# A change to a kernel

A Trainium2 kernel in raw Bass. Each change is traced through the code before it is run; then its result is given, and at the end why.

## The inputs

From the reference program:

~~~python
D_MODEL = 1024
BATCH = 1
SEQ = 256
DEPTH = 1
HEAD_DIM = 64
ROT_DIM = HEAD_DIM // 4
ROPE_THETA = 500000.0
NORM_EPS = 1e-6
NEG_INF = -1e30
BIG = 1e30
A_HEADS = 8
A_BLOCK = 256
A_TOPK = 3
A_QBLOCK = 64
B_HEADS = 8
B_KV_HEADS = 2
B_GROUP = B_HEADS // B_KV_HEADS
CMP_LEN = 32
CMP_STRIDE = 16
CMP_HIDDEN = 256
SLC_BLOCK = 64
SLC_TOPN = 16
WINDOW = 512
B_QBLOCK = 64
PEER_HEADS = 8
PEER_NKEYS = 128
PEER_N = PEER_NKEYS * PEER_NKEYS
PEER_QDIM = 256
PEER_HALF = PEER_QDIM // 2
PEER_TOPK = 16
PEER_CHUNK = 128
A_WIDTH = A_HEADS * HEAD_DIM
B_WIDTH = B_HEADS * HEAD_DIM
B_KV_WIDTH = B_KV_HEADS * HEAD_DIM
N_BRANCH = 2
IN_COLS = 3 * A_WIDTH + B_WIDTH + 6 * B_KV_WIDTH + 3 * B_HEADS + N_BRANCH * D_MODEL
DEPTH_2 = 2
CHUNK = 64
MEM_LEN = 256
SGU_BLOCK = 128
A_GROUPS = 4
A_WIDTH_2 = D_MODEL // 2
A_GROUP_DIM = A_WIDTH_2 // A_GROUPS
POOL_WINDOWS = (2, 4, 8, 16)
B_WIDTH_2 = D_MODEL // 2
B_GROUP_DIM = B_WIDTH_2 // len(POOL_WINDOWS)
C_WIDTH = D_MODEL
CONV_K = 3
def setup_inputs(seed=0):
    out = dict(first_inputs(seed))
    for name, value in second_inputs(seed + 1).items():
        if name != "x":
            out[name + "_2"] = value
    return out
def setup_inputs(seed=0):
    import zlib
    import numpy as np
    out = dict(_drawn_inputs(seed))
    spreads = {}
    factors = {'b_merge': 3.157,
     'a_q_g': 4.745,
     'a_k_g': 4.021,
     'b_q_g': 4.045,
     'b_kc_g': 6.275,
     'b_ks_g': 5.648,
     'b_kw_g': 5.597,
     'cmp_pos_k': 4.902,
     'cmp_k_b1': 8.0,
     'cmp_k_b2': 8.0,
     'cmp_v_b1': 5.91,
     'cmp_v_b2': 3.634,
     'sgu_ln_g_2': 7.22,
     'sgu_ln_b_2': 25.642,
     'sgu_b_2': 3.167,
     'ffn_conv_b_2': 8.0,
     'pool_scale_2': 3.466}
    for name, (base, spread) in spreads.items():
        noise = np.random.default_rng([zlib.crc32(name.encode()), seed]).standard_normal(out[name].shape)
        drawn = base * np.exp(spread * noise) if base else spread * noise
        out[name] = __import__('jax').numpy.asarray(drawn.astype(out[name].dtype))
    for name, factor in factors.items():
        out[name] = (out[name] * factor).astype(out[name].dtype)
    return out
~~~

## The kernel

This version passes the check below. Parts that the changes do not touch are left out, as marked.

~~~python
from contextlib import ExitStack
import numpy as np
import concourse.bass as bass
from concourse import mybir
F32 = mybir.dt.float32
F16 = mybir.dt.float16
U32 = mybir.dt.uint32
ALU = mybir.AluOpType
ACT = mybir.ActivationFunctionType
AXX = mybir.AxisListType.X
P = 128
D = 1024
KT = D // P
T = 256
TT = T // P
NEG = -1e30
NORM_EPS = 1e-6
LN_EPS = 1e-5
ALPHA = 4.0 ** 0.25
SLOT = 2048
RING = 4
HEAD = 64
ROT = 16
QSCALE = HEAD ** -0.5
PAIRS = 4
QK_COLS = 28 * HEAD
V_A = QK_COLS
V_B = V_A + 512
PROJ = V_B + 256
NCMP, CMP_LEN, CMP_STRIDE = 15, 32, 16
CJ = CMP_LEN // 2
EXPERT_BLOCKS = 128
HALF_BLOCKS = EXPERT_BLOCKS // 2
SPARSE_A = 64
SPARSE_B = 40
SETS_B = P // SPARSE_B
SPARSE = SPARSE_A + SPARSE_B
DENSE = T - SPARSE
GROUP = 8
GROUPS = DENSE // GROUP
PAIRS_HALF = 64
PAIRS_B = -(-P // SETS_B)
CHUNKS = PAIRS_HALF + PAIRS_B
PH_LATE = 4
DOTS_HEAD = 4
DOTS_EARLY = DOTS_HEAD * PH_LATE
DOTS_SCORES = (5, 5, 5, 4, 4)
DOTS_GATES = DOTS_EARLY + sum(DOTS_SCORES)
DOTS_SUMS = (4, 4, 4, 4, 3)
DOTS_PICK = 3
DOTS_FIRST = 76
TURNS_UP = 116
TURNS_DOWN = 164
GATES_AT = 22
WEIGH_AT = 8
WEIGH_GROUP = 7
LAST_ADDS = 16
ROWS = 7
U_FIRST = 96
def u_fetch(m):
    return m if m < U_FIRST else m + PAIRS_HALF
def v_fetch(m):
    return m + U_FIRST if m < PAIRS_HALF else m + CHUNKS
TOPK = 16
PH = 8
GSCALE = 4096.0
FT = 22
FT_TAIL = 4
FT_PAIRS = FT // 2 - FT_TAIL
FT_TILED = 3
C_TILED = 3
C_SEVEN = 12 - C_TILED
FT_SEVEN = FT - FT_TILED
def up_bank(j):
    return 4 + 2 * (j % 2) if j < FT_TILED + 2 else 2 * (j % 2)
def turn_banks(n, i):
    if n < 2:
        return ((0, 1), (2, 3))[i] if n == 0 else ((4, 5), (0, 1))[i]
    return (0, 1) if i == 0 else (4, 5)
def conv_bank(n):
    return 1 + n
def c_bank(s):
    return 6 - 2 * s if s < 2 else 2 * (s % 2)
XH = 4
XSCALE = 256.0 ** -0.5
K0_FIRST = 2
KV_EARLY = K0_FIRST + 4
SECTIONS = [("k0a", K0_FIRST), ("proj", 10), ("bc", 1), ("mgate_a", 4), ("cmp", 4), ("mgate_b", 4),
            ("v0", 4), ("merge", 4), ("w_out", 4), ("peer_q", 8), ("k1", 4), ("v1", 4),
            ("k0b", 4 - K0_FIRST),
            ("peer_u", HALF_BLOCKS), ("peer_v", HALF_BLOCKS),
            ("ab_pool", 2), ("ab_v", 2), ("ab_out", 4),
            ("q0", 4), ("o0", 4), ("ffn0", 33),
            ("c_in", 12), ("c_out", 4),
            ("q1", 4), ("o1", 4), ("ffn1", 33)]
START, SLOTS = {}, 0
for _name, _n in SECTIONS:
    START[_name] = SLOTS
    SLOTS += _n
SMALL = {}
_at = 0
for _name, _n in [("ident", P), ("causal", 2 * P), ("cmp_mask", TT * HEAD), ("any_cmp", TT),
# ... lines 103 to 105 left out
                  ("ffn_conv", 2 * FT * 4), ("c_conv", KT * 3), ("fold", HEAD), ("fold_b", SPARSE_B)]:
# ... lines 107 to 113 left out
for _name, _n in [("sgu_w", 4 * P), ("pool_w", 4 * P), ("sgu_ln", 1024), ("inv_count", 4 * T),
                  ("ln", 6 * 2 * D)]:
# ... lines 116 to 128 left out
    def link(self, ins):
        self.inc(ins)
        self.eng.wait_ge(self.sem, self.n + self.more)
def build(nc, streams, small_d, first_d, second_d, mem_d, x_d, u_rows, v_rows, held_d, kv_scratch, out_d):
    ctx = ExitStack()
    with ctx:
# ... lines 135 to 139 left out
        xres = sb("xres", [P, TT, D])
# ... lines 141 to 144 left out
        stat = sb("stat", [P, 96])
        exps = sb("minus_half", [P, 16])
        mark_cell = sb("mark_cell", [P, 1])
        sel16 = sb("sel16", [P, 4, DENSE], F16)
        e1 = sb("e1", [P, 2, 2, GROUP, HEAD], F16)
        e2 = sb("e2", [P, 2, GROUP, P], F16)
        e_same = sb("e_same", [P, 2, GROUP, HEAD], F16)
# ... lines 152 to 154 left out
        H_WORDS = EXPERT_BLOCKS * DENSE
        ARENA = H_WORDS + (ROWS + 4) * D + KT * T + KT * T
        arena = sb("arena", [P, ARENA])
        ps = ctx.enter_context(nc.psum_tensor("ps", [P, 8, 512], F32))
# ... lines 159 to 162 left out
        class Area:
            at = 0
            def take(self, n):
                a, self.at = self.at, self.at + n
                assert self.at <= ARENA, self.at
# ... lines 168 to 178 left out
        xn = a1.take(TT * D).rearrange("p (i n) -> p i n", i=TT)
        mark = a1.at
        qkv = a1.take(TT * PROJ).rearrange("p (i n) -> p i n", i=TT)
        qkT = a1.take(14 * T).rearrange("p (j t) -> p j t", j=14)
        mark_kv = a1.at
# ... lines 184 to 187 left out
        mark_hid = a1.at
# ... lines 189 to 193 left out
        mark_prob = a1.at
# ... lines 195 to 197 left out
        prob_and_PT = arena[:, mark_prob:a1.at]
        softm = a1.take(2 * 24).rearrange("p (b n) -> p b n", b=2)
        assert a1.at <= ARENA - KT * T
# ... lines 201 to 209 left out
        a_kv.at = mark_kv
# ... lines 211 to 214 left out
        assert a_kv.at <= mark_hid
        a2 = Area()
        a2.at = N_FIRST
        pqT = a2.take(16 * T).rearrange("p (j t) -> p j t", j=16)
        assert a2.at <= mark - TT * D
        a2.at = HALF_BLOCKS * DENSE
# ... lines 221 to 237 left out
        assert a2.at <= H_WORDS
        a3 = Area()
        a3.at = H_WORDS
        fetched = a3.take(ROWS * D).rearrange("p (b n) -> p b n", b=ROWS)
        x_sparse = a3.take(2 * D).rearrange("p (s n) -> p s n", s=2)
        sparse_sum = a3.take(2 * D).rearrange("p (s n) -> p s n", s=2)
        x_wide = sparse_sum[:, 1, :].rearrange("p (k n) -> p k n", k=KT)
        xres_T = a3.take(KT * T).rearrange("p (k t) -> p k t", k=KT)
        H = arena[:, 0:H_WORDS].rearrange("p (n t) -> p n t", n=EXPERT_BLOCKS)
# ... lines 247 to 256 left out
        held_at = N_SECOND_EARLY + 3 * 2 * D
        held = arena[:, held_at:held_at + 2 * SLOT].rearrange("p (s n) -> p s n", s=2)
        HELD_FREE = START["peer_v"] + HALF_BLOCKS // 2 + -(-(held_at + 2 * SLOT - HALF_BLOCKS * DENSE) // (2 * DENSE))
        y2T = a4.take(8 * T).rearrange("p (j t) -> p j t", j=8)
        kv_all = a4.take(4 * KT * T)
        mark2 = a4.at
# ... lines 263 to 269 left out
        a5.at = mark2
# ... lines 271 to 276 left out
        a6.at = mark2
# ... lines 278 to 292 left out
        a7.at = mark2
# ... lines 294 to 302 left out
        slot_done = sem("slot_done")
# ... lines 304 to 306 left out
        dve_step, act_step, pool_step = sem("dve_step"), sem("act_step"), sem("pool_step")
# ... lines 308 to 334 left out
        expert_psum, expert_gelu = sem("expert_psum"), sem("expert_gelu")
# ... lines 336 to 344 left out
        moments_ready, ln_rstd = sem("moments_ready"), sem("ln_rstd")
        tile_psum, q_psum = sem("tile_psum"), sem("q_psum")
        xPT_by_dve, xo_by_dve = sem("xPT_by_dve"), sem("xo_by_dve")
        uv_ready, sgu_psum, ya_ready, yaT_psum = sem("uv_ready"), sem("sgu_psum"), sem("ya_ready"), sem("yaT_psum")
        y2_by_act, y2_by_dve = sem("y2_by_act"), sem("y2_by_dve")
        xb_copied, pooled_ready, pool_psum = sem("xb_copied"), sem("pooled_ready"), sem("pool_psum")
        xkv_ready, xq_ready = sem("xkv_ready"), sem("xq_ready")
        first_half_in, mem_half_in = sem("first_half_in"), sem("mem_half_in")
        mem_in, kv_spilled, kv_in = sem("mem_in"), sem("kv_spilled"), sem("kv_in")
        k0b_spilled = sem("k0b_spilled")
        v_psum, kv1_spilled = sem("v_psum"), sem("kv1_spilled")
        xs_psum, xmax_ready, xexp_ready = sem("xs_psum"), sem("xmax_ready"), sem("xexp_ready")
        xprob_ready, xPT_psum, xPT_ready = sem("xprob_ready"), sem("xPT_psum"), sem("xPT_ready")
        xo_psum, xo_ready = sem("xo_psum"), sem("xo_ready")
        ffn_g_copied, ffn_conv_ready, ffn_gelu, ffn_hid = (
            sem("ffn_g_copied"), sem("ffn_conv_ready"), sem("ffn_gelu"), sem("ffn_hid"))
        pads_zero = sem("pads_zero")
        x_sums_ready, w_sums_ready = sem("x_sums_ready"), sem("w_sums_ready")
        first_copied, seven_added = sem("first_copied"), sem("seven_added")
        h_sums_ready, down_w_ready = sem("h_sums_ready"), sem("down_w_ready")
        first_out_ready = sem("first_out_ready")
        c_h_copied, c_ready = sem("c_h_copied"), sem("c_ready")
        cx_sums_ready, cw_sums_ready = sem("cx_sums_ready"), sem("cw_sums_ready")
        c_first_copied, c_added = sem("c_first_copied"), sem("c_added")
        units = [("moba", p, i) for p in range(PAIRS) for i in range(TT)] + \
                [("nsa", p, i) for p in range(PAIRS) for i in range(TT)]
        NU = len(units)
        TILES = (1, 0)
        IN_ORDER = (0, 1)
        QUERY_BANKS = (4, 5, 2, 3, 4, 5, 4, 5)
        block = ctx.enter_context(nc.Block())
        @block.sync
        def _(sp):
            half = SLOT // 2
            sp.dma_start(ring[:, 0, 0:half], streams[0][0][:, 0:half]).then_inc(first_half_in, 16)
            sp.dma_start(ring[:, 0, half:], streams[0][0][:, half:]).then_inc(loaded[0], 16)
            for i in range(TT):
                sp.dma_start(xres[:, i, :], x_d[i * P:(i + 1) * P, :]).then_inc(x_in[i], 16)
            for r in range(1, RING):
                sp.dma_start(ring[:, r, :], streams[0][r]).then_inc(loaded[r], 16)
            for part, stream in enumerate(streams):
                first_slot = part * STREAM_PART
                begin = RING if part == 0 else 0
                with sp.Fori(begin // RING, stream.shape[0] // RING) as n:
                    for r in range(RING):
                        sp.wait_ge(slot_done, n * RING + (first_slot - RING + r + 1))
                        sp.dma_start(ring[:, r, :], stream[n * RING + r]).then_inc(loaded[r], 16)
                for r in range(stream.shape[0] % RING):
                    n = stream.shape[0] // RING * RING + r
                    sp.wait_ge(slot_done, first_slot + n - RING + 1)
                    sp.dma_start(ring[:, r, :], stream[n]).then_inc(loaded[r], 16)
            for i in range(TT):
                for hf in range(2):
                    sp.wait_ge(x_ready, 12 + 2 * i + hf + 1)
                    c = slice(512 * hf, 512 * (hf + 1))
                    sp.dma_start(out_d[i * P:(i + 1) * P, c], xres[:, i, c]).then_inc(out_stored, 16)
            sp.wait_ge(out_stored, 64)
        @block.tensor
        def _(pe):
# ... lines 404 to 411 left out
            def feature_major(w, bank, act, tiles=(0, 1)):
                for t in tiles:
                    for k in range(KT):
                        ins = pe.matmul(ps[:, bank, t * T:(t + 1) * T],
# ... lines 416 to 418 left out
            def token_major(w, bank0, act, k0, kn, first_k, last_k):
                for i in range(TT):
                    for k in range(kn):
                        ins = pe.matmul(ps[:, bank0 + i, :], act[:, k0 + k, i * P:(i + 1) * P],
# ... lines 423 to 425 left out
            def turn_tile(n, o, order=IN_ORDER):
# ... lines 427 to 430 left out
                source, i = xn if n < 2 else xres, order[o]
                for hf, bank in enumerate(turn_banks(n, o)):
                    for k in range(4):
                        c = (4 * hf + k) * P
                        ins = pe.transpose(ps[:, bank, k * P:(k + 1) * P], source[:, i, c:c + P], ident)
                    ins.then_inc(xt_psum, 1)
            def tiles_out(weights, act_of, n, start=range(8), ready=None, bank0=4, order=IN_ORDER):
                held = []
                for o, i in enumerate(order):
                    for s in range(4):
                        if ready:
                            ready(o, s)
                        if o == 0:
                            held.append(weights(s))
                        elif s == 3 and n is not None:
                            turn_tile(n, 0, order)
                        if n is None and o == 1:
                            continue
                        for hf in range(2):
                            for k in range(2):
                                ins = pe.matmul(ps[:, bank0 + 2 * o + hf, :], act_of(2 * s + k, i),
                                                held[s][:, k * D + hf * 512:k * D + (hf + 1) * 512],
                                                start=(bank0 + 2 * o + hf in start and s == 0 and k == 0),
                                                stop=(s == 3 and k == 1))
                        if o == 1:
                            ins.then_inc(slot_done, 1)
                        elif s == 3:
                            ins.then_inc(tile_psum, 1)
                if n is None:
                    for hf in range(2):
                        for s in range(4):
                            for k in range(2):
                                ins = pe.matmul(ps[:, bank0 + 2 + hf, :], act_of(2 * s + k, 1),
                                                held[s][:, k * D + hf * 512:k * D + (hf + 1) * 512],
                                                start=(bank0 + 2 + hf in start and s == 0 and k == 0),
                                                stop=(s == 3 and k == 1))
                            if hf:
                                ins.then_inc(slot_done, 1)
                        if hf == 0:
                            ins.then_inc(tile_psum, 1)
            def y2_tile(k, i):
                return y2T[:, k, i * P:(i + 1) * P]
            def tiles_in(n, weights, banks, between=None, after=None, order=IN_ORDER):
                held = []
                for o, i in enumerate(order):
                    if n == 1:
                        pe.wait_ge(xT_by_dve, 4 + 2 * o + 2)
                    else:
                        pe.wait_ge(xT_by_act, 2 * (n - 3) + i + 1)
                        pe.wait_ge(xT_by_dve, 8 + 2 * (n - 3) + i + 1)
                    for s, bank in enumerate(banks):
                        if o == 0:
                            held.append(weights(s))
                            if n == 1 and s == 2:
                                pe.wait_ge(x_ready, 2)
                            if s == len(banks) - 1:
                                turn_tile(n, 1, order)
                        elif n == 1:
                            pe.wait_ge(pq_ready, s + 1)
                        for t in range(2):
                            for k in range(KT):
                                ins = pe.matmul(ps[:, bank, t * T + i * P:t * T + (i + 1) * P],
                                                held[s][:, k * 2 * P + t * P:k * 2 * P + (t + 1) * P],
# ... lines 494 to 596 left out
            def scores(u):
# ... lines 598 to 603 left out
                for r in range(2):
                    rows = slice(HEAD * r, HEAD * (r + 1))
                    bank = 2 * (u % 2) + r
                    if kind == "moba":
                        ins = pe.matmul(ps[:, bank, 0:n], qkT[rows, p, i * P:(i + 1) * P],
                                        qkT[rows, 4 + p, 0:n], start=True, stop=True)
                    else:
                        ins = pe.matmul(ps[:, bank, 0:2 * n].rearrange("q (b n) -> q b n", b=2),
# ... lines 612 to 717 left out
            tiles_out(lambda s: slot("w_out", s), lambda k, i: mT[:, k, i * P:(i + 1) * P], 1, ready=merged, bank0=0,
# ... lines 719 to 750 left out
            for q in range(4):
                for k in (2 * q, 2 * q + 1):
                    for i in range(TT):
                        c = (k % 2) * T + i * P
                        ins = pe.transpose(ps[:, q, c:c + P], xres[:, i, k * P:(k + 1) * P], ident)
# ... lines 756 to 776 left out
                feature_major(slot("k0b", c), 4 + c % 2, memT).then_inc(slot_done, 1)
            pe.wait_ge(xres_T_ready, 2)
            base_u, base_v = START["peer_u"], START["peer_v"]
            def place_wait(place, turns):
                pe.wait_ge(loaded[place % RING], 16 * (place // RING + 1) + turns * 16)
                return ring[:, place % RING, :]
            def up_block(w, o, n, first=False):
                if not first:
                    pe.wait_ge(expert_gelu, n - 1)
                for k in range(KT):
                    ins = pe.matmul(ps[:, o % 2, 0:DENSE], w[:, (o % 2) * D + k * P:(o % 2) * D + (k + 1) * P],
                                    xT[:, k, 0:DENSE], start=(k == 0), stop=(k == KT - 1))
                ins.then_inc(slot_done if o % 2 else expert_psum, 1)
            def down_block(w, o, n, last=False):
                for k in range(KT):
                    c = (k % 2) * T
                    ins = pe.matmul(ps[:, 4 + k // 2, c:c + DENSE],
                                    w[:, (o % 2) * D + k * P:(o % 2) * D + (k + 1) * P],
                                    H[:, n, :], start=False, stop=last, skip_group_check=True)
                if o % 2:
                    ins.then_inc(slot_done, 1)
            def gates(q, b, hf, first=False):
                pe.wait_ge(e_ready, q + 1)
                if not first:
                    pe.wait_ge(gates_applied, q - 1)
                for t in range(GROUP):
                    for part in range(2):
                        ins = pe.matmul(ps[:, 2 + b, t * HEAD:(t + 1) * HEAD], e2[:, b, t, :],
                                        e1[:, b, part, t, :], start=(part == 0), stop=(part == 1))
                ins.then_inc(gates_psum, 1)
            def up_turn(m, blocks, n0, turns, first=False):
                for o in range(blocks):
                    if o % 2 == 0:
                        w = place_wait(base_u + (n0 + o) // 2, turns)
                    up_block(w, o, m * blocks + n0 + o, first and o < 2)
            up_turn(0, 8, 0, 0, first=True)
            with pe.Fori(1, HALF_BLOCKS // 8 - 1) as m:
                up_turn(m, 8, 0, m)
            pe.wait_ge(xres_T_ready, 4)
            for n, i in enumerate(TILES):
                pe.wait_ge(routed_ready, n + 1)
                for j in range(4):
                    ins = pe.transpose(ps[:, 2 + n, j * P:(j + 1) * P], routed[:, i, j, :], ident)
                ins.then_inc(routed_psum, 1)
            up_turn(HALF_BLOCKS // 8 - 1, 8, 0, HALF_BLOCKS // 8 - 1)
            pe.wait_ge(sel_ready, 2)
            def mixed(hf):
                g = 0
                for o in range(HALF_BLOCKS):
                    place = (base_u, base_v)[hf] + (HALF_BLOCKS * (1 - hf) + o) // 2
                    if o % 2 == 0:
                        w = place_wait(place, 0)
                    if hf == 0:
                        up_block(w, o, HALF_BLOCKS + o)
                    else:
                        down_block(w, o, o)
                    while g < GROUPS and g * (HALF_BLOCKS - 2) <= o * GROUPS:
                        gates(hf * GROUPS + g, (hf * GROUPS + g) % 2, hf, first=(hf == 0 and g < 2))
                        g += 1
                assert g == GROUPS
# ... lines 837 to 840 left out
            pe.wait_ge(gates_applied, GROUPS)
            for b in range(4):
                pe.matmul(ps[:, 4 + b, :], zeros[:], zeros[:].unsqueeze(1).to_broadcast([P, 4, P]),
                          start=True, stop=False, skip_group_check=True)
            mixed(1)
            def down_turn(m, turns, last=False):
                for o in range(8):
                    if o % 2 == 0:
                        w = place_wait(base_v + (HALF_BLOCKS + o) // 2, turns)
                    down_block(w, o, m * 8 + HALF_BLOCKS + o, last=False)
            pe.wait_ge(gates_applied, 2 * GROUPS)
# ... lines 852 to 880 left out
            def ab_u(i):
                for k in range(KT):
                    ins = pe.matmul(ps[:, (3, 5)[i], :], xT[:, k, i * P:(i + 1) * P],
                                    held[:, k // 4, (k % 4) * 512:(k % 4 + 1) * 512],
# ... lines 885 to 891 left out
            for k in range(KT):
                for part, (name, n) in enumerate((("fold", SPARSE_A), ("fold_b", SPARSE_B))):
                    c = (k % 2) * T + (T - SPARSE_A, DENSE)[part]
                    ins = pe.matmul(ps[:, 4 + k // 2, c:c + n], sparse_sum[:, part, k * P:(k + 1) * P], sm(name),
# ... lines 896 to 977 left out
            def seven_products(w, bank, x_sum, w_sum, sums_ready, wanted):
                x11, x21, x22 = xT[:, 0:4, 0:P], xT[:, 4:8, 0:P], xT[:, 4:8, P:T]
                x1, x2, x3, x4 = (x_sum[:, n] for n in range(4))
                def product(b, c, weight, x):
                    for k in range(4):
                        ins = pe.matmul(ps[:, bank + b, c * P:(c + 1) * P], weight[:, k, :], x[:, k, :],
# ... lines 984 to 993 left out
            def feed_forward(layer):
# ... lines 995 to 1006 left out
                def down(m):
# ... lines 1008 to 1011 left out
                    def product(bank, x, weight):
                        return pe.matmul(ps[:, bank, :], x, weight, start=(m == 0),
                                         stop=(m == FT_PAIRS - 1 and bank < 4))
# ... lines 1015 to 1056 left out
        def _(act):
# ... lines 1058 to 1062 left out
            def row_squares(n):
                for o, i in enumerate(TILES if n else IN_ORDER):
# ... lines 1065 to 1068 left out
                    act.activation(xn[:, i, :], xres[:, i, :], ACT.Square,
                                   accum_out=stat[:, 2 * n + o:2 * n + o + 1]).then_inc(squares_ready, 1)
# ... lines 1071 to 1085 left out
            def merge_gate(n, done, bank):
                act.wait_ge(slot_done, done)
                for t in range(2):
                    a = SMALL["b_merge"][0] + 2 * n + t
                    ins = act.activation(gT[:, 2 * n + t, :], ps[:, bank, t * T:(t + 1) * T],
# ... lines 1091 to 1225 left out
            def expert_act(n, b, m):
# ... lines 1227 to 1230 left out
                act.activation(H[:, n, :], ps[:, b, 0:DENSE], ACT.Gelu_apprx_tanh).then_inc(expert_gelu, 1)
            at = 12
            with act.Fori(0, at) as n:
# ... lines 1234 to 1237 left out
            with act.Fori(at, GATES_AT) as n:
# ... lines 1239 to 1241 left out
            with act.Fori(GATES_AT, HALF_BLOCKS // 2) as n:
# ... lines 1243 to 1249 left out
            with act.Fori(HALF_BLOCKS // 2, HALF_BLOCKS // 2 + WEIGH_AT) as n:
# ... lines 1251 to 1253 left out
            with act.Fori(HALF_BLOCKS // 2 + WEIGH_AT, EXPERT_BLOCKS // 2) as n:
# ... lines 1255 to 1258 left out
            act.dma_start(held, held_d.rearrange("s p n -> p s n")).then_inc(held_in, 16)
# ... lines 1260 to 1277 left out
            for q in range(4):
                act.wait_ge(xt_psum, 8 + q + 1)
                act.copy(xres[:, q // 2, (q % 2) * 512:(q % 2 + 1) * 512], ps[:, (6, 7, 0, 1)[q], :])\
# ... lines 1281 to 1288 left out
            def cross(layer):
# ... lines 1290 to 1298 left out
                def xexp(i, b):
                    act.wait_ge(xmax_ready, 4 * layer + 2 * i + b + 1)
                    for h in (2 * b, 2 * b + 1):
                        ins = act.activation(xprob[:, h, :], ps[:, 6 + b, (h % 2) * T:(h % 2 + 1) * T], ACT.Exp,
                                             bias=stat[:, 32 + h:33 + h], scale=XSCALE,
                                             accum_out=stat[:, 28 + h:29 + h])
# ... lines 1305 to 1382 left out
        def _(dve):
# ... lines 1384 to 1397 left out
            def add_proj(c):
# ... lines 1399 to 1403 left out
                link(dve.tensor_tensor(p_sum43, p_sum2.unsqueeze(1).to_broadcast([P, 2, T]),
# ... lines 1405 to 1409 left out
            def scaled(n, o, i):
                dve.wait_ge(rstd_ready, 2 * n + o + 1)
                dve.tensor_scalar(xn[:, i, :], xres[:, i, :], stat[:, 4 + 2 * n + o:5 + 2 * n + o],
                                  None, ALU.mult).then_inc(xn_ready, 1)
            def gained(n, o, i):
                g0 = SMALL["norm_g"][0] + KT * n
                for hf in range(2):
                    dve.wait_ge(xt_psum, 4 * n + 2 * o + hf + 1)
                    g = small[:, g0 + 4 * hf:g0 + 4 * hf + 4].unsqueeze(2).to_broadcast([P, 4, P])
# ... lines 1419 to 1436 left out
            def head_norm(grp):
# ... lines 1438 to 1444 left out
                st = stat[:, 8:8 + TT * nh]
                link(dve.tensor_tensor(s_, src, src, ALU.mult))
                dve.tensor_reduce(st.rearrange("p (i h) -> p i h", i=TT),
# ... lines 1448 to 1450 left out
                for i in range(TT):
                    v = qkv[:, i, c0:c0 + w].rearrange("p (h d) -> p h d", h=nh)
                    rs = stat[:, 24 + i * nh:24 + (i + 1) * nh].unsqueeze(2).to_broadcast([P, nh, HEAD])
# ... lines 1454 to 1456 left out
                for i in range(TT):
                    if grp < 3:
                        v = qkv[:, i, c0:c0 + w].rearrange("p (h d) -> p h d", h=nh)
                        g = small[:, ga:ga + HEAD].unsqueeze(1).to_broadcast([P, nh, HEAD])
                    else:
                        v = qkv[:, i, c0:c0 + w].rearrange("p (s h d) -> p s h d", s=2, h=2)
                        g = small[:, ga:ga + 2 * HEAD].rearrange("p (s d) -> p s d", s=2)\
                            .unsqueeze(2).to_broadcast([P, 2, 2, HEAD])
# ... lines 1465 to 1468 left out
                for i in range(TT):
                    v = qkv[:, i, c0:c0 + w].rearrange("p (h d) -> p h d", h=nh)
                    for o in range(2):
                        s = small[:, sa + ROT * i + 8 * o:sa + ROT * i + 8 * o + 8]\
                            .unsqueeze(1).to_broadcast([P, nh, 8])
# ... lines 1474 to 1476 left out
                for i in range(TT):
                    v = qkv[:, i, c0:c0 + w].rearrange("p (h d) -> p h d", h=nh)
                    c = small[:, ca + ROT * i:ca + ROT * (i + 1)].unsqueeze(1).to_broadcast([P, nh, ROT])
# ... lines 1480 to 1490 left out
            dve.tensor_copy(iota_ah[:], sm("iota")[:, 0:TOPK].unsqueeze(2).to_broadcast([P, TOPK, PH]))
# ... lines 1492 to 1503 left out
            for kv in range(2):
# ... lines 1505 to 1511 left out
                for g in range(2):
                    v = XT[:, 2 * kv + g, :].rearrange("p (n j z) -> p j n z", j=8, z=2)
                    for a in range(2):
                        pe_ = small[:, pa + 8 * a:pa + 8 * a + 8].unsqueeze(2).to_broadcast([P, 8, NCMP])
# ... lines 1516 to 1572 left out
            def compressed_keys():
# ... lines 1574 to 1580 left out
                dve.tensor_reduce(stat[:, 40:41], kcs[:, 1, :], AXX, ALU.add).then_inc(kc_square, 1)
            def compressed_norm():
                dve.wait_ge(kc_rstd, 1)
                for g in range(2):
                    rows, cols = slice(HEAD * g, HEAD * (g + 1)), slice(HEAD * g, HEAD * (g + 1))
                    ins = dve.scalar_tensor_tensor(kc2[rows, cols], kcs[rows, 0, :], stat[rows, 41:42],
# ... lines 1587 to 1612 left out
            def add_out(o, i):
                if o == 0:
                    dve.wait_ge(tile_psum, 1)
                else:
                    dve.wait_ge(slot_done, START["w_out"] + 4)
                for hf in range(2):
                    v = xres[:, i, 512 * hf:512 * (hf + 1)]
# ... lines 1620 to 1622 left out
            for o, i in enumerate(TILES):
# ... lines 1624 to 1628 left out
            for k in range(KT):
                dve.memset(x_wide[:, k, SETS_B * SPARSE_B:], 0.0)
                dve.tensor_copy(x_wide[:, k, 0:SETS_B * SPARSE_B].rearrange("p (e t) -> p e t", e=SETS_B),
                                xT[:, k, DENSE:DENSE + SPARSE_B].unsqueeze(1)
                                .to_broadcast([P, SETS_B, SPARSE_B])).then_inc(x_wide_ready, 1)
# ... lines 1634 to 1668 left out
            def candidates(heads):
                tv = top_v.rearrange("p (h s) k -> p h s k", s=2)
                c4 = cand.rearrange("p h (a b) -> p h a b", a=TOPK)
                for h in heads:
                    ins = dve.tensor_tensor(c4[:, h], tv[:, h, 0, :].unsqueeze(2).to_broadcast([P, TOPK, TOPK]),
                                            tv[:, h, 1, :].unsqueeze(1).to_broadcast([P, TOPK, TOPK]), ALU.add)
                link(ins)
            def pick(i, h0, nh, between=0):
# ... lines 1677 to 1682 left out
                for n in range(2):
# ... lines 1684 to 1689 left out
                    link(dve.tensor_tensor(pk, d16.unsqueeze(2).to_broadcast(wide),
                                           iota_ah[:, :, hs].unsqueeze(1).to_broadcast(wide), ALU.is_equal))
                    link(dve.tensor_tensor(pk, pk, top16[:, n, :, hs].unsqueeze(1).to_broadcast(wide), ALU.mult))
# ... lines 1693 to 1696 left out
            def shift_gates():
                dve.tensor_tensor(gate, val, val[:, :, 0:1].to_broadcast([P, PH, TOPK]), ALU.subtract)\
                    .then_inc(gate_shift, 1)
            def stage_rows(half):
# ... lines 1701 to 1704 left out
                for r, dst in enumerate((pairs, pairs_out)):
# ... lines 1706 to 1729 left out
            def finish_gates(turn_no, i):
# ... lines 1731 to 1733 left out
                link(dve.tensor_tensor(gate, gate, gate_r[:, 1, :].unsqueeze(2).to_broadcast([P, PH, TOPK]),
                                       ALU.mult))
                gf = gate.rearrange("p h k -> p (h k)")
                if i == 1:
                    up_rows, b_rows = slice(P - SPARSE_A, P), slice(0, P // 2)
                    gates_of = gf[up_rows].rearrange("p (m r) -> p r m", r=2)
                    for r, dst in enumerate((pairs, pairs_out)):
                        dve.tensor_copy(dst[up_rows, 1, 0:PAIRS_HALF], gates_of[:, r])
# ... lines 1742 to 1746 left out
                link(dve.tensor_scalar(gf, gf, GSCALE, None, ALU.mult))
# ... lines 1748 to 1759 left out
            def row_adds(count):
                for m in range(adds_done[0], adds_done[0] + count):
                    f, part = v_fetch(m), m // PAIRS_HALF
                    b = f % ROWS
                    dve.wait_ge(row_in[b], 16 * (f // ROWS + 1))
                    total = sparse_sum[:, part, :]
                    if m % PAIRS_HALF == 0:
                        dve.tensor_scalar(total, fetched[:, b, :], dots[:, 0, m:m + 1], None, ALU.mult)\
                            .then_inc(row_added, 1)
                    else:
                        dve.wait_ge(row_added, m)
                        dve.scalar_tensor_tensor(total, fetched[:, b, :], dots[:, 0, m:m + 1], total,
                                                 ALU.mult, ALU.add).then_inc(row_added, 1)
                adds_done[0] += count
            def row_turns(upto):
                for turn in range(dots_done[0] + adds_done[0], upto):
                    if turn < U_FIRST or U_FIRST + PAIRS_HALF <= turn < CHUNKS + PAIRS_HALF:
                        row_dots(1)
                    else:
                        row_adds(1)
            row_dots(DOTS_FIRST - dots_done[0])
            for n, i in enumerate(TILES):
                dve.wait_ge(routed_psum, n + 1)
                w = min(P, DENSE - i * P)
                dve.tensor_copy(sel16[:, :, i * P:i * P + w],
                                ps[:, 2 + n, :].rearrange("p (j t) -> p j t", j=4)[:, :, 0:w]).then_inc(sel_ready, 1)
            dve.wait_ge(sel_ready, 2)
            dve.wait_ge(iota_ready, 1)
            def one_hots(g, q, b, hf, first=False):
                if not first:
                    dve.wait_ge(gates_psum, q - 1)
                def key(j, n):
                    return sel16[:, j, g * GROUP:(g + 1) * GROUP].unsqueeze(2).to_broadcast([P, GROUP, n])
                def numbers(a, n):
                    return iota16[:, a:a + n].unsqueeze(1).to_broadcast([P, GROUP, n])
                dve.tensor_tensor(e2[:, b], numbers(0, P), key(1, P), ALU.is_equal)
                link(dve.tensor_tensor(e_same[:, b], numbers(hf * HEAD, HEAD), key(0, HEAD), ALU.is_equal))
                gates_of = sel16[:, 2:4, g * GROUP:(g + 1) * GROUP].unsqueeze(3).to_broadcast([P, 2, GROUP, HEAD])
                dve.tensor_tensor(e1[:, b], e_same[:, b].unsqueeze(1).to_broadcast([P, 2, GROUP, HEAD]), gates_of,
                                  ALU.mult).then_inc(e_ready, 1)
            def apply_gates(g, q, b, hf):
                dve.wait_ge(gates_psum, q + 1)
                h = H[:, hf * HALF_BLOCKS:(hf + 1) * HALF_BLOCKS, g * GROUP:(g + 1) * GROUP]
                dve.scalar_tensor_tensor(h, h, 1.0 / GSCALE, ps[:, 2 + b, :].rearrange("p (t n) -> p n t", t=GROUP),
                                         ALU.mult, ALU.mult).then_inc(gates_applied, 1)
            def weigh(c, gelu, ready):
                dve.wait_ge(gelu, 1)
                dve.tensor_tensor(dots[:, 0, c], dots[:, 1, c], pairs[:, 1, c], ALU.mult).then_inc(ready, 1)
                dve.wait_ge(ready, 1)
            for hf in range(2):
                dve.wait_ge(expert_gelu, HALF_BLOCKS * (hf + 1))
                for g in range(GROUPS):
                    if hf == 0 and g == WEIGH_GROUP:
                        dve.wait_ge(pairs_in, 16 * (3 + SETS_B))
                        weigh(slice(0, PAIRS_HALF), dot_gelu, weight_ready)
                    q = hf * GROUPS + g
                    one_hots(g, q, q % 2, hf, first=(hf == 0 and g < 2))
                    if g:
                        apply_gates(g - 1, q - 1, (q - 1) % 2, hf)
                    a, b = ((DOTS_FIRST, TURNS_UP), (TURNS_UP, TURNS_DOWN))[hf]
                    row_turns(a + (b - a) * (g + 1) // GROUPS)
                apply_gates(GROUPS - 1, (hf + 1) * GROUPS - 1, ((hf + 1) * GROUPS - 1) % 2, hf)
            row_adds(PAIRS_HALF - adds_done[0])
            row_dots(CHUNKS - dots_done[0])
            weigh(slice(PAIRS_HALF, CHUNKS), dot_gelu_b, weight_b_ready)
            row_adds(CHUNKS - LAST_ADDS - adds_done[0])
            def residual(i, q):
                c = slice(i * P, (i + 1) * P)
                dve.tensor_tensor(xT[:, 2 * q:2 * q + 2, c],
                                  ps[:, 4 + q, :].rearrange("p (k t) -> p k t", k=2)[:, :, c],
                                  xres_T[:, 2 * q:2 * q + 2, c], ALU.add).then_inc(x2_ready, 1)
            dve.wait_ge(slot_done, START["ab_pool"])
            for q in range(4):
                residual(0, q)
            row_adds(CHUNKS - adds_done[0])
            for q in range(4):
                dve.wait_ge(peer_psum, q + 1)
                residual(1, q)
            dve.wait_ge(x2_ready, 8)
            dve.memset(mark_cell[:], 0.0).then_inc(arena_free, 1)
            def turned(n, i):
                dve.wait_ge(xt_psum, 4 * n + 2 * i + 2)
# ... lines 1842 to 1855 left out
            for g, s_ in enumerate((pool_b, pool_c, pool_b, pool_c)):
                ins = dve.tensor_tensor(s_[:, g, 16:PADT], s_[:, g, 16:PADT], inv_count[:, g, :], ALU.mult)
            link(ins)
            for g, s_ in enumerate((pool_b, pool_c, pool_b, pool_c)):
# ... lines 1860 to 1863 left out
            for i in range(TT):
                st = stat[:, 64 + 12 * i:70 + 12 * i]
                link(dve.bn_stats(st, v_sb[:, i, :]))
                dve.bn_aggr(stat[:, 50 + 2 * i:52 + 2 * i], st).then_inc(moments_ready, 1)
            for i in range(TT):
                dve.wait_ge(ln_rstd, i + 1)
                v = v_sb[:, i, :]
                link(dve.tensor_scalar(v, v, stat[:, 50 + 2 * i:51 + 2 * i], stat[:, 54 + i:55 + i],
                                       ALU.subtract, ALU.mult))
                link(dve.tensor_tensor(v, v, sgu_ln[:, 0, :], ALU.mult))
                dve.tensor_tensor(v, v, sgu_ln[:, 1, :], ALU.add).then_inc(uv_ready, 1)
            ba = SMALL["sgu_b"][0]
            dve.wait_ge(act_step, 2)
            for i in range(TT):
                dve.wait_ge(sgu_psum, i + 1)
                for g in range(4):
                    v = u_sb[:, i, g * P:(g + 1) * P]
                    ins = dve.scalar_tensor_tensor(v, ps[:, 2 + 2 * i, g * P:(g + 1) * P],
                                                   small[:, ba + g:ba + g + 1], v, ALU.add, ALU.mult)
                ins.then_inc(ya_ready, 1)
            for i in range(TT):
                dve.wait_ge(yaT_psum, i + 1)
                dve.tensor_copy(y2T[:, 0:4, i * P:(i + 1) * P],
                                ps[:, 2 + i, :].rearrange("p (g t) -> p g t", g=4)).then_inc(y2_by_dve, 1)
            def layer_norm(n, done):
                if n == 0:
                    dve.wait_ge(xres_back, 4)
                for i in range(TT):
                    if i == 0:
                        dve.wait_ge(tile_psum, n + 2)
                    elif n < 5:
                        dve.wait_ge(slot_done, done)
                    a = 64 + 12 * i
                    if n == 5 and i == 1:
                        for hf in range(2):
                            if hf == 0:
                                dve.wait_ge(tile_psum, n + 3)
                            else:
                                dve.wait_ge(slot_done, done)
                            v = xres[:, i, 512 * hf:512 * (hf + 1)]
                            link(dve.tensor_tensor(v, v, ps[:, 4 + 2 * i + hf, :], ALU.add))
                            ins = dve.bn_stats(stat[:, a + 6 * hf:a + 6 * hf + 6], v)
                    else:
                        for hf in range(2):
                            v = xres[:, i, 512 * hf:512 * (hf + 1)]
                            if n % 3 == 2:
                                ins = dve.tensor_tensor(v, v, ps[:, 4 + 2 * i + hf, :], ALU.add)
                            else:
                                ins = dve.scalar_tensor_tensor(v, v, ALPHA, ps[:, 4 + 2 * i + hf, :],
                                                               ALU.mult, ALU.add)
                        link(ins)
                        for hf in range(2):
                            ins = dve.bn_stats(stat[:, a + 6 * hf:a + 6 * hf + 6], xres[:, i, 512 * hf:512 * (hf + 1)])
                    link(ins)
                    dve.bn_aggr(stat[:, 50 + 2 * i:52 + 2 * i], stat[:, a:a + 12]).then_inc(moments_ready, 1)
                    dve.wait_ge(second_ln_in, 16 * (n + 1))
                    dve.wait_ge(moments_ready, 2 * n + i + 3)
                    parts = (slice(0, 512), slice(512, D)) if n == 5 else (slice(0, D),)
                    for c in parts:
                        v = xres[:, i, c]
                        ins = dve.scalar_tensor_tensor(v, v, stat[:, 50 + 2 * i:51 + 2 * i], ln_p[:, n, 0, c],
                                                       ALU.subtract, ALU.mult)
                    link(ins)
                    dve.wait_ge(ln_rstd, 2 * n + 3 + i)
                    for c in parts:
                        v = xres[:, i, c]
                        dve.scalar_tensor_tensor(v, v, stat[:, 54 + i:55 + i], ln_p[:, n, 1, c],
                                                 ALU.mult, ALU.add).then_inc(x_ready, 1)
                    if n < 5:
                        turned(n + 3, i)
            layer_norm(0, START["ab_out"] + 4)
            def cross(layer):
                def xmax(i, b):
                    dve.wait_ge(xs_psum, 4 * layer + 2 * i + b + 1)
                    top = stat[:, 60 + 2 * b:62 + 2 * b]
                    link(dve.tensor_reduce(top, ps[:, 6 + b, :].rearrange("p (h t) -> p h t", h=2), AXX, ALU.max))
                    dve.tensor_scalar(stat[:, 32 + 2 * b:34 + 2 * b], top, -XSCALE, None, ALU.mult)\
                        .then_inc(xmax_ready, 1)
                def xscale(i, b):
                    dve.wait_ge(xexp_ready, 4 * layer + 2 * i + b + 1)
                    inv = stat[:, 36 + 2 * b:38 + 2 * b]
                    link(dve.reciprocal(inv, stat[:, 28 + 2 * b:30 + 2 * b]))
                    v = xprob[:, 2 * b:2 * b + 2, :]
                    dve.tensor_tensor(v, v, inv.unsqueeze(2).to_broadcast([P, 2, T]), ALU.mult)\
# ... lines 1948 to 1985 left out
            def feed_forward(layer):
# ... lines 1987 to 1992 left out
                def add_seven(j):
# ... lines 1994 to 1999 left out
                    link(dve.tensor_tensor(sum43, sum2.unsqueeze(1).to_broadcast([P, 2, P]),
# ... lines 2001 to 2043 left out
                def sums_of_out():
                    def half_row(i, hf):
                        return xres[:, i, 512 * hf:512 * (hf + 1)]
                    dve.wait_ge(slot_done, b0 + FT + FT_PAIRS)
                    for v, bank in ((half_row(0, 1), 3), (half_row(1, 0), 2), (half_row(1, 1), 2)):
                        dve.scalar_tensor_tensor(v, v, ALPHA, ps[:, bank, :], ALU.mult, ALU.add)
# ... lines 2050 to 2101 left out
            def c_add(s):
# ... lines 2103 to 2107 left out
                link(dve.tensor_tensor(c_sum43, c_sum2.unsqueeze(1).to_broadcast([P, 2, P]),
# ... lines 2109 to 2120 left out
            for s in range(C_SEVEN):
# ... lines 2122 to 2124 left out
                m, part = 1 + s // 3, s % 3
                if part == 1:
                    conv_gated(2 * m, c_parts[:, 0, 0], c_parts[:, 0, 1], c_parts[:, 1, 0])
                elif part == 2:
# ... lines 2129 to 2137 left out
        def _(pool):
# ... lines 2139 to 2144 left out
            def row_inverse(n):
                for i in range(TT):
                    c = 2 * n + i
                    pool.wait_ge(squares_ready, c + 1)
                    inv_root(stat[:, 4 + c:5 + c], stat[:, c:c + 1], 1, 1.0 / D, NORM_EPS).then_inc(rstd_ready, 1)
# ... lines 2150 to 2154 left out
            for grp in range(4):
                n = 16 if grp < 3 else 8
                pool.wait_ge(qk_squares, grp + 1)
                inv_root(stat[:, 24:24 + n], stat[:, 8:8 + n], n, 1.0 / HEAD, NORM_EPS).then_inc(qk_rstd, 1)
            pool.wait_ge(kc_square, 1)
            inv_root(stat[:, 41:42], stat[:, 40:41], 1, 1.0 / HEAD, NORM_EPS).then_inc(kc_rstd, 1)
# ... lines 2161 to 2181 left out
            for m in range(U_FIRST):
# ... lines 2183 to 2190 left out
                if m == ROWS + DOTS_GATES - 1:
                    pool.wait_ge(pairs_staged, 3)
                    pool.dma_start(pairs[0:SPARSE_A, 1, 0:PAIRS_HALF], pairs_out[SPARSE_A:P, 1]).then_inc(pairs_in, 16)
                    for e in range(SETS_B):
                        pool.dma_start(pairs[SPARSE_B * e:SPARSE_B * (e + 1), :, PAIRS_HALF:],
                                       pairs_out_b[b_first:b_first + SPARSE_B, :, PAIRS_B * e:PAIRS_B * (e + 1)])\
# ... lines 2197 to 2218 left out
            def load_ln(n):
                a = N_SECOND_EARLY + 2 * D * n
                if n:
                    pool.wait_ge(second_ln_in, 16 * n)
                pool.dma_start(second[:, a:a + 2 * D], second_d[:, a:a + 2 * D]).then_inc(second_ln_in, 16)
# ... lines 2224 to 2230 left out
            def ln_inverse(k):
                for i in range(TT):
                    pool.wait_ge(moments_ready, 2 * k + i + 1)
                    inv_root(stat[:, 54 + i:55 + i], stat[:, 51 + 2 * i:52 + 2 * i], 1, 1.0, LN_EPS)\
# ... lines 2235 to 2248 left out
def _slots_rows(w):
    m = w.shape[0] // 256
    return w.reshape(m, 2, P, D).transpose(0, 2, 1, 3).reshape(m, P, SLOT)
def _stream(a):
    w_in = a["w_in"][0]
    cols, at = {}, 0
    for name, n in [("aq", 512), ("ak", 512), ("av", 512), ("bq", 512), ("bkc", 128), ("bvc", 128),
                    ("bks", 128), ("bvs", 128), ("bkw", 128), ("bvw", 128), ("bgate", 24), ("mgate", 2048)]:
        cols[name] = w_in[:, at:at + n]
        at += n
    bq = cols["bq"].reshape(D, 2, 4, HEAD).transpose(0, 2, 1, 3).reshape(D, 512)
# ... lines 2260 to 2266 left out
    up_b = a["w_up_b"][0].reshape(2, 4, HEAD, D).transpose(1, 0, 2, 3).reshape(512, D)
    ups = [u.reshape(4, P, 2, 512).transpose(2, 1, 0, 3).reshape(2, P, SLOT) for u in (up_a, up_b)]
    merge = np.stack([ups[0][0], ups[1][0], ups[0][1], ups[1][1]])
    u_t = a["peer_u"][0].reshape(EXPERT_BLOCKS, P, KT, P).transpose(0, 3, 2, 1).reshape(EXPERT_BLOCKS, P, D)
    u_t = u_t.reshape(HALF_BLOCKS, 2, P, D).transpose(0, 2, 1, 3).reshape(HALF_BLOCKS, P, SLOT)
    v_r = a["peer_v"][0].reshape(HALF_BLOCKS, 2, P, D).transpose(0, 2, 1, 3).reshape(HALF_BLOCKS, P, SLOT)
    ab = a["ab_w_in_2"][0]
    kvs = []
    for layer in range(2):
        kv = a["xa_wkv_2"][layer]
        kvs.append((_slots_feature(kv[:, 0:D]), _slots_token(kv[:, D:])))
# ... lines 2278 to 2281 left out
    for layer in range(2):
        if layer == 1:
            c = a["c_w_in_2"][0].reshape(D, 3, KT, P).transpose(0, 2, 1, 3).reshape(D, 3 * D)
# ... lines 2285 to 2287 left out
        up = a["ffn_w_up_2"][layer].reshape(D, 2, FT, P).transpose(0, 2, 1, 3).reshape(D, 2 * FT * P)
# ... lines 2289 to 2293 left out
def _small(a):
    out = np.zeros((P, N_SMALL), np.float32)
    def put(name, v):
        at, n = SMALL[name]
        out[:, at:at + n] = np.asarray(v).reshape(-1, n)
# ... lines 2299 to 2322 left out
    put("fold_b", np.concatenate([np.eye(SPARSE_B)] * SETS_B + [np.zeros((P - SETS_B * SPARSE_B, SPARSE_B))]))
# ... lines 2324 to 2345 left out
def kernel(**inputs):
# ... lines 2347 to 2352 left out
    arrays = {f"stream_{n}": v for n, v in enumerate(parts)} | {"small_params": _small(a), "first_params": _first(a),
# ... lines 2354 to 2360 left out
    out = nc.dram_tensor("out_dram", (T, D), F32, kind="ExternalOutput").ap()
# ... lines 2362 to 2365 left out
    return r.results[0]["out_dram"].reshape(1, T, D)
~~~

## The check

Each version is built for the chip and then run in the instruction-level simulator with its race detector on. The run must end, and the outputs must be finite and agree with the reference within bounds. A version can fail by a data race, a semaphore race, a deadlock, NaN or inf, wrong values, a read of memory that it has not written, or a refusal by the build. The simulator fills memory that was never written with NaN and refuses most reads of bytes that still belong to an earlier tile. The race detector takes semaphore waits and drains, with what follows from them, as order. Queue order serves between TensorE's matmuls and transposes, except in the row-tile case below; on another engine it does not order a compute instruction's write after an earlier compute instruction's read, whatever the distance. It also counts as data races, when nothing orders them, two engines on one PSUM bank and 32-partition quadrant, reads included; two matmuls from different row tiles of one tiling mode into one bank and quadrant; and two Pool instructions in which different Q7 cores both read or both write the same 16 partitions, the cores being counted from each operand's start partition. A wait on an engine's compute instruction covers its earlier compute instructions. Most reads of SBUF or PSUM bytes last written under another tensor's name are refused, padding included.

## Change 1, to the kernel above

~~~diff
--- before.py
+++ after.py
@@ -370,6 +370,7 @@
                 [("nsa", p, i) for p in range(PAIRS) for i in range(TT)]
         NU = len(units)
         TILES = (1, 0)
+        LAST_PARTS = ((0, 512), (512, 768), (768, D))
         IN_ORDER = (0, 1)
         QUERY_BANKS = (4, 5, 2, 3, 4, 5, 4, 5)
         block = ctx.enter_context(nc.Block())
@@ -457,16 +458,17 @@
                         elif s == 3:
                             ins.then_inc(tile_psum, 1)
                 if n is None:
-                    for hf in range(2):
+                    for a, b in LAST_PARTS:
+                        bank, c = bank0 + 2 + a // 512, a % 512
                         for s in range(4):
                             for k in range(2):
-                                ins = pe.matmul(ps[:, bank0 + 2 + hf, :], act_of(2 * s + k, 1),
-                                                held[s][:, k * D + hf * 512:k * D + (hf + 1) * 512],
-                                                start=(bank0 + 2 + hf in start and s == 0 and k == 0),
+                                ins = pe.matmul(ps[:, bank, c:c + b - a], act_of(2 * s + k, 1),
+                                                held[s][:, k * D + a:k * D + b],
+                                                start=(bank in start and s == 0 and k == 0),
                                                 stop=(s == 3 and k == 1))
-                            if hf:
+                            if b == D:
                                 ins.then_inc(slot_done, 1)
-                        if hf == 0:
+                        if b < D:
                             ins.then_inc(tile_psum, 1)
             def y2_tile(k, i):
                 return y2T[:, k, i * P:(i + 1) * P]
@@ -1895,14 +1897,16 @@
                         dve.wait_ge(slot_done, done)
                     a = 64 + 12 * i
                     if n == 5 and i == 1:
-                        for hf in range(2):
-                            if hf == 0:
-                                dve.wait_ge(tile_psum, n + 3)
+                        for part, (c, end) in enumerate(LAST_PARTS):
+                            if end < D:
+                                dve.wait_ge(tile_psum, n + 3 + part)
                             else:
                                 dve.wait_ge(slot_done, done)
-                            v = xres[:, i, 512 * hf:512 * (hf + 1)]
-                            link(dve.tensor_tensor(v, v, ps[:, 4 + 2 * i + hf, :], ALU.add))
-                            ins = dve.bn_stats(stat[:, a + 6 * hf:a + 6 * hf + 6], v)
+                            v = xres[:, i, c:end]
+                            link(dve.tensor_tensor(v, v, ps[:, 4 + 2 * i + c // 512, c % 512:c % 512 + end - c], ALU.add))
+                            for at in range(c, end, 256):
+                                g = 64 + 6 * (at // 256)
+                                ins = dve.bn_stats(stat[:, g:g + 6], xres[:, i, at:at + 256])
                     else:
                         for hf in range(2):
                             v = xres[:, i, 512 * hf:512 * (hf + 1)]
@@ -1915,7 +1919,8 @@
                         for hf in range(2):
                             ins = dve.bn_stats(stat[:, a + 6 * hf:a + 6 * hf + 6], xres[:, i, 512 * hf:512 * (hf + 1)])
                     link(ins)
-                    dve.bn_aggr(stat[:, 50 + 2 * i:52 + 2 * i], stat[:, a:a + 12]).then_inc(moments_ready, 1)
+                    st = stat[:, 64:88] if n == 5 and i == 1 else stat[:, a:a + 12]
+                    dve.bn_aggr(stat[:, 50 + 2 * i:52 + 2 * i], st).then_inc(moments_ready, 1)
                     dve.wait_ge(second_ln_in, 16 * (n + 1))
                     dve.wait_ge(moments_ready, 2 * n + i + 3)
                     parts = (slice(0, 512), slice(512, D)) if n == 5 else (slice(0, D),)
~~~

### Trace

1. The diff, hunk by hunk.
 - A new constant `LAST_PARTS = ((0, 512), (512, 768), (768, D))`.
 - `tiles_out`, branch `n is None`: the second token tile's output is produced in three column parts instead of two. It touches banks `bank0 + 2` and `bank0 + 3`, `tile_psum`, `slot_done` and `held[s]`.
 - `layer_norm`, branch `n == 5 and i == 1`: three adds instead of two, waits on `tile_psum` and `slot_done`, and `bn_stats` per 256 columns into `stat[:, 64:88]`.
 - `bn_aggr` reads `stat[:, 64:88]` in that branch.

2. PE addresses. With `bank0 = 4`:
 - (0, 512) gives bank 6, c = 0, width 512, weights `k*D + 0 : k*D + 512`.
 - (512, 768) gives bank 4+2+1 = 7, c = 0, width 256, weights `k*D + 512 : k*D + 768`.
 - (768, 1024) gives bank 7, c = 256, width 256, weights `k*D + 768 : k*D + 1024`.

 The three parts cover columns 0 to 1023 once, and each output stays in one bank of 512 fp32. Widths of lhsT and rhs agree with the outputs. The call that reaches this branch is in left-out lines; DVE reads `ps[:, 4 + 2 * i + c // 512, ...]` with i = 1, banks 6 and 7, so the pairing implies `bank0 = 4`.

3. Does the split of bank 7 damage the accumulation? Parts 1 and 2 share bank 7. If 7 is in `start`, part 2's first matmul (s = 0, k = 0) clears the bank's written bits. The Trainium skill's PSUM page says such a matmul clears bits over the whole bank and not the data. Part 1 has by then issued all eight of its matmuls, and TensorE matmuls complete in program order, so nothing accumulates into columns 0:256 afterwards. If 7 is not in `start`, bits and earlier partial sums remain for both halves. Either way the values are right.

4. Semaphore counts. `tiles_out` raises `tile_psum` once for tile 0 (`elif s == 3`). `layer_norm` waits `n + 2` for i = 0, which is 7 at n = 5. Then part 0 raises it to 8 and part 1 to 9, both under `if b < D`. DVE waits `n + 3 + part`: part 0 is 8, part 1 is 9. Part 2 has `end == D` and waits `slot_done` at `done`. PE raises `slot_done` on s = 0..3 for `b == D`, four times, as before for `hf == 1`. The counts meet, so no deadlock; each value has one producer, the PE queue.

5. The statistics. For c = 0, `at` is 0 and 256, giving g = 64 and 70. For c = 512, g = 76. For c = 768, g = 82. The last slice ends at 88, inside the 96 columns of `stat`. Each group has 256 elements, so four equal groups feed `bn_aggr`, and the 24 columns of `stat[:, 64:88]` are all written. Was `stat[:, 64:76]` still being read by tile 0's aggregation? Tile 0 ran `dve.wait_ge(moments_ready, 2 * n + i + 3)` = 13 on its own aggregation before going on, so that read is finished. ACT or Pool reads of moments use columns 50 to 55, not these.

6. DVE dependencies. Each `tensor_tensor` into `xres[:, i, c:end]` is inside `link`, which increments and waits before the `bn_stats` that read it. The first three `bn_stats` have no increment of their own, but the final `link(ins)` covers earlier DVE instructions before `bn_aggr`. That part is ordered.

7. Bank ownership while the parts overlap. The old order was: PE finishes bank 6, raises `tile_psum` to 8, then writes bank 7; DVE reads bank 6 meanwhile and touches bank 7 only after `slot_done` reaches `done`. Two different banks, so no clash.
 In the new order, bank 6 is as before. Then PE runs part 1:
 `ins = pe.matmul(ps[:, 7, 0:256], ...)` eight times, then `ins.then_inc(tile_psum, 1)` gives 9.
 With no wait in between, PE goes on to eight matmuls into `ps[:, 7, 256:512]`.
 DVE passes `dve.wait_ge(tile_psum, 9)` and issues `dve.tensor_tensor(v, v, ps[:, 7, 0:256], ALU.add)`.

8. Is there an ordering between that DVE read and PE's part 2 writes? On the DVE side the only preceding waits in this branch are `tile_psum` 8 and 9 and its own links; `slot_done` is waited for only in part 2, after the read. On the PE side the added loop contains no wait at all: `held[s]` is already fetched, and `act_of` is an address expression whose waits, if any, were passed for the same tile in part 0. No semaphore from DVE's part 1 add goes back to PE. The read and writes are unordered in both directions.

9. Do disjoint columns save it? The outputs span 128 partitions, all four quadrants, in bank 7. The Trainium skill's PSUM page states that a TensorE write and a VectorE read on one bank and quadrant collide even on disjoint columns, and that guarding goes by bank and quadrant. The check counts this as a data race. It does not depend on the layout of `start` or on unseen PE lines, since the part 2 matmuls directly follow the increment that releases the read.

10. Weighing. Addresses, counts, accumulation bits, statistics and DVE links hold. The fault is the bank 7 access: DVE reading columns 0:256 while PE writes 256:512 with only `tile_psum` 9 between. The missing order exists on every schedule, and nothing earlier in the kernel is altered. The forecast is a data race reported as a PSUM bank conflict.

Verdict before the run: it fails with a data race (chance of passing: 4 in 100).

### Result

The version failed with a data race.

~~~text
PsumBankConflict: PSUM bank conflict (core 0): DVE READ(ps) and the earlier PE WRITE(ps) both use PSUM bank 7, partitions 0-31, and nothing orders them: the earlier instruction is PE instruction #6363 and engine DVE is only synchronized with PE instructions through #6355.
Prior Instruction I-6915 :  PE Matmult out=[dt.float32@ps_set+3840:[[4096, 128], [1, 256]]] in=[dt.float32@ring_set+1792:[[8192, 128], [1, 256]], dt.float32@arena_set+32648:[[34816, 128], [1, 128]]] start_tensor_calc=False stop_tensor_calc=True tile_size=(128, 128) tile_position=(0, 0)  update:S[slot_done]++1
Current Instruction I-11549 : DVE TensorTensor wait:S[tile_psum]>=9 out=[dt.float32@xres_set+1536:[[2048, 128], [1, 256]]] in=[dt.float32@xres_set+1536:[[2048, 128], [1, 256]], dt.float32@ps_set+3584:[[4096, 128], [1, 256]]] op=AluOpType.add  update:S[dve_step]++1
~~~

## Trying a fix

Steps 7 to 9 found it. DVE reads ps+3584 after `tile_psum` 9, hence PE #6355; PE #6363, eight matmuls later, writes ps+3840, also bank 7. A semaphore from the DVE add must hold PE's last part; bank and accumulation stay unchanged.

~~~diff
--- before.py
+++ after.py
@@ -367,4 +367,5 @@
         cx_sums_ready, cw_sums_ready = sem("cx_sums_ready"), sem("cw_sums_ready")
         c_first_copied, c_added = sem("c_first_copied"), sem("c_added")
+        last_added = sem("last_added")
         units = [("moba", p, i) for p in range(PAIRS) for i in range(TT)] + \
                 [("nsa", p, i) for p in range(PAIRS) for i in range(TT)]
@@ -461,4 +462,6 @@
                     for a, b in LAST_PARTS:
                         bank, c = bank0 + 2 + a // 512, a % 512
+                        if b == D:
+                            pe.wait_ge(last_added, 2)
                         for s in range(4):
                             for k in range(2):
@@ -1904,5 +1907,7 @@
                                 dve.wait_ge(slot_done, done)
                             v = xres[:, i, c:end]
-                            link(dve.tensor_tensor(v, v, ps[:, 4 + 2 * i + c // 512, c % 512:c % 512 + end - c], ALU.add))
+                            dve.tensor_tensor(v, v, ps[:, 4 + 2 * i + c // 512, c % 512:c % 512 + end - c], ALU.add)\
+                                .then_inc(last_added, 1)
+                            dve.wait_ge(last_added, part + 1)
                             for at in range(c, end, 256):
                                 g = 64 + 6 * (at // 256)
~~~

PE starts columns 256:512 of bank 7 only after the first two adds have completed, and the third add still waits for `slot_done`. `tile_psum` 8 and 9 precede the PE wait, so no circle forms. Replacing `link` keeps each add before its `bn_stats`. The remaining risks are another left-out call with n None, the semaphore total, and a value fault in the four-group statistics; all look small. Chance of passing: 90 in 100.

The patched version passed the check.

The run confirms the order from `last_added` and that the four-group statistics stay within bounds; the patched version was not run on a chip. The fault is cured: PE waits for two adds, and the three parts remain. Given up is the overlap of the second add with the last part's matmuls; the one `bn_stats` that follows that add may still overlap them. The forecast's left-out-call risk did not show. The printed lines show no other place to mend.

## Why change 1 failed

The deciding rule is in the check and in the Trainium skill's PSUM page: two engines on one bank and 32-partition quadrant need an order, even at disjoint columns. Before the change, each count released a whole bank: `tile_psum` 8 released bank 6 while the PE wrote bank 7, and bank 7 was read after `slot_done` reached `done`.

A chip can be harmed too. The skill page reports `PSUM_COLLISION`, status 1004 and mostly wrong data for colliding reads when the accesses overlap in time. This kernel was not run on a chip.

The trace in hindsight. Steps 7 to 9 decided it, and they hold. The sums recount: waits 7, 8, 9; four `slot_done` increments; `stat` columns 64 to 87.

Step 2 inferred `bank0 = 4` from a left-out call, and the offsets in the message settle it. Step 8 took it that `act_of` brings no further wait; the message's "nothing orders them" bears that out. Step 3 covers both cases of the left-out `start` argument; the failing run stopped before it could test the values. The patched version keeps the same three parts, the same `start` and the same statistics, and its pass agrees with steps 3 and 5.

To carry over. When a matmul output is released to another engine in smaller column parts, check whether the producer's next part writes the same PSUM bank and quadrant before a wait on the reader. Disjoint columns in one bank and quadrant do not separate the two engines.
